# A change to a kernel

A Trainium2 kernel in raw Bass. Each change is traced through the code before it is run; then its result is given, and at the end why.

## The inputs

From the reference program:

~~~python
D_MODEL = 1024
BATCH = 1
SEQ = 1024
DEPTH = 1
GRID_W = 64
CTX_LEN = 256
N_HEADS = 8
N_KV_HEADS = 2
HEAD_DIM = 128
Q_PER_KV = N_HEADS // N_KV_HEADS
ATTN_WIDTH = N_HEADS * HEAD_DIM
KV_WIDTH = N_KV_HEADS * HEAD_DIM
WINDOW = 128
BLOCK = 128
ROPE_THETA = 10000.0
D_RNN = D_MODEL
N_LRU_BLOCKS = 16
LRU_BLOCK = D_RNN // N_LRU_BLOCKS
LRU_C = 8.0
LRU_CONV_W = 4
LRU_CONV_LEFT = 2
N_DIRS = 2
D_FF = 3 * D_MODEL
FFN_CONV_W = 3
N_MOD = 6
EPS = 1e-6
NEG_INF = -1e30
IN_SPLITS = (D_RNN, D_RNN, ATTN_WIDTH, KV_WIDTH, KV_WIDTH, D_MODEL, D_MODEL)
D_IN = sum(IN_SPLITS)
kernel_name = 'hybrid_rglru_swa_convffn_prefix_dit'
_drawn_inputs = setup_inputs
def setup_inputs(seed: int = 0) -> dict:
    key = jax.random.key(seed)
    ks = jax.random.split(key, 32)
    def nrm(k, shape, scale):
        return jax.random.normal(k, shape, jnp.float32) * scale
    u = jax.random.uniform(ks[14], (DEPTH, N_DIRS, D_RNN), jnp.float32, 0.9, 0.999)
    a0 = u ** (1.0 / LRU_C)
    return {
        'x': nrm(ks[0], (BATCH, SEQ, D_MODEL), 1.0),
        'c': nrm(ks[1], (BATCH, D_MODEL), 1.0),
        'ctx': nrm(ks[2], (BATCH, CTX_LEN, D_MODEL), 1.0),
        'c_ctx': nrm(ks[3], (D_MODEL,), 1.0),
        'w_mod': nrm(ks[4], (DEPTH, D_MODEL, N_MOD * D_MODEL), 0.5 * D_MODEL ** -0.5),
        'b_mod': nrm(ks[5], (DEPTH, N_MOD * D_MODEL), 0.02),
        'norm1_w': 1.0 + nrm(ks[6], (DEPTH, D_MODEL), 0.02),
        'w_in': nrm(ks[7], (DEPTH, D_MODEL, D_IN), D_MODEL ** -0.5),
        'lru_conv_w': nrm(ks[8], (DEPTH, LRU_CONV_W, D_RNN), LRU_CONV_W ** -0.5),
        'lru_conv_b': nrm(ks[9], (DEPTH, D_RNN), 0.02),
        'gate_a_w': nrm(ks[10], (DEPTH, N_DIRS, N_LRU_BLOCKS, LRU_BLOCK, LRU_BLOCK), LRU_BLOCK ** -0.5),
        'gate_a_b': nrm(ks[11], (DEPTH, N_DIRS, D_RNN), 0.02),
        'gate_x_w': nrm(ks[12], (DEPTH, N_DIRS, N_LRU_BLOCKS, LRU_BLOCK, LRU_BLOCK), LRU_BLOCK ** -0.5),
        'gate_x_b': nrm(ks[13], (DEPTH, N_DIRS, D_RNN), 0.02),
        'lru_lambda': jnp.log(a0) - jnp.log1p(-a0),
        'sink_logit': nrm(ks[15], (DEPTH, N_HEADS), 0.5),
        'w_o_rnn': nrm(ks[16], (DEPTH, D_RNN, D_MODEL), D_RNN ** -0.5),
        'w_o_attn': nrm(ks[17], (DEPTH, ATTN_WIDTH, D_MODEL), ATTN_WIDTH ** -0.5),
        'w_out': nrm(ks[18], (DEPTH, D_MODEL, D_MODEL), D_MODEL ** -0.5),
        'norm2_w': 1.0 + nrm(ks[19], (DEPTH, D_MODEL), 0.02),
        'w_up': nrm(ks[20], (DEPTH, D_MODEL, 2 * D_FF), D_MODEL ** -0.5),
        'ffn_conv_w': nrm(ks[21], (DEPTH, FFN_CONV_W, 2 * D_FF), FFN_CONV_W ** -0.5),
        'ffn_conv_b': nrm(ks[22], (DEPTH, 2 * D_FF), 0.02),
        'w_down': nrm(ks[23], (DEPTH, D_FF, D_MODEL), D_FF ** -0.5),
        'final_norm_w': 1.0 + nrm(ks[24], (D_MODEL,), 0.02),
    }
def setup_inputs(seed=0):
    import zlib
    import numpy as np
    out = dict(_drawn_inputs(seed))
    spreads = {}
    factors = {'ctx': 2.918,
     'norm1_w': 6.571,
     'gate_a_b': 21.744,
     'gate_x_b': 8.0,
     'sink_logit': 8.0,
     'norm2_w': 8.0,
     'ffn_conv_b': 8.0,
     'final_norm_w': 8.028}
    for name, (base, spread) in spreads.items():
        noise = np.random.default_rng([zlib.crc32(name.encode()), seed]).standard_normal(out[name].shape)
        drawn = base * np.exp(spread * noise) if base else spread * noise
        out[name] = __import__('jax').numpy.asarray(drawn.astype(out[name].dtype))
    for name, factor in factors.items():
        out[name] = (out[name] * factor).astype(out[name].dtype)
    return out
~~~

## The kernel

This version passes the check below. Parts that the changes do not touch are left out, as marked.

~~~python
import numpy as np
import concourse.bass as bass
from concourse import mybir
from contextlib import ExitStack
P = 128
D_MODEL, SEQ, CTX = 1024, 1024, 256
GRID_W, N_HEADS, HEAD_DIM, N_KV = 64, 8, 128, 2
Q_PER_KV = N_HEADS // N_KV
KV_WIDTH = N_KV * HEAD_DIM
D_FF = 3 * D_MODEL
LRU_C, N_MOD = 8.0, 6
EPS, NEG = 1e-6, -1e30
ROPE_THETA = 10000.0
KC = D_MODEL // P
# ... lines 15 to 17 left out
HALF = 512
# ... lines 19 to 25 left out
COL_R, COL_RG, COL_Q = 0, D_MODEL, 2 * D_MODEL
COL_K = 3 * D_MODEL
COL_V = COL_K + KV_WIDTH
COL_GA = COL_V + KV_WIDTH
COL_GB = COL_GA + D_MODEL
C_LAM, C_N1, C_BMOD, C_LCW, C_LCB = 0, 16, 24, 72, 104
# ... lines 32 to 38 stand in the diff
A_S1, A_S2, A_Q, A_S4, A_S5 = 15, 31, 41, 49, 65
A_ST2 = 73
def rope_tables():
    half = HEAD_DIM // 2
    inv = (np.float32(ROPE_THETA) ** (-np.arange(0, half, 2, dtype=np.float32) / np.float32(half))).astype(np.float32)
    row = np.repeat(np.arange(SEQ // GRID_W), GRID_W).astype(np.float32)
    col = np.tile(np.arange(GRID_W), SEQ // GRID_W).astype(np.float32)
    cos, sin = np.zeros((P, SEQ), np.float32), np.zeros((P, SEQ), np.float32)
    for axis, pos in enumerate((row, col)):
# ... lines 48 to 55 left out
    before = np.where(k >= q, 0.0, NEG).astype(np.float32)
    after = np.where(k <= q, 0.0, NEG).astype(np.float32)
    return np.stack([before, after], 1)
def build(nc, D, out):
    f32, f32r, bf16 = mybir.dt.float32, mybir.dt.float32r, mybir.dt.bfloat16
    ALU, ACT, AX = mybir.AluOpType, mybir.ActivationFunctionType, mybir.AxisListType
    ds = bass.ds
    mult, add, sub = ALU.mult, ALU.add, ALU.subtract
    SCALE = float(HEAD_DIM) ** -0.5
    CONST = 16512
    RING = CONST + 6144
    HX = RING + 6 * 4096
    B = HX + 65536
    at = {}
    def sb(name, off, shape, dt=f32):
        at[name] = (off, off + (2 if dt == bf16 else 4) * int(np.prod(shape[1:])))
        assert at[name][1] <= 229368, name
        return nc.alloc_sbuf_tensor_at(name, shape, dt, offset=off)
# ... lines 74 to 105 left out
    wst = [sb(f"wst{s}", RING + 4096 * s, [P, KC, P]) for s in range(2)]
    whi2 = sb("whi_both", RING + 8192, [P, 2, KC, P], f32r)
    wlo2 = sb("wlo_both", RING + 16384, [P, 2, KC, P], f32r)
    whi = [whi2[:, s, :, :] for s in range(2)]
    wlo = [wlo2[:, s, :, :] for s in range(2)]
# ... lines 111 to 133 left out
    Y = sb("Y", B, [P, KC, SEQ])
    s1 = B + 32768
    sr = [sb(f"sr{d}", s1 + 5120 * d, [P, ALL]) for d in range(2)]
    si = [sb(f"si{d}", s1 + 10240 + 5120 * d, [P, ALL]) for d in range(2)]
    aa = [sb(f"aa{d}", s1 + 20480 + 5120 * d, [P, ALL]) for d in range(2)]
    qq = [sb(f"qq{d}", s1 + 30720 + 5120 * d, [P, ALL]) for d in range(2)]
    gst = sb("gst", s1 + 40960, [P, 4, P])
    ghi = sb("ghi", s1 + 43008, [P, 4, P], f32r)
    glo = sb("glo", s1 + 45056, [P, 4, P], f32r)
    xc = [sb("xc0", s1 + 47104, [P, ALL]), sb("xc1", s1 + 62464, [P, ALL])]
    xch = sb("xch", s1 + 52224, [P, ALL], f32r)
    xcl = sb("xcl", s1 + 57344, [P, ALL], f32r)
# ... lines 146 to 151 stand in the diff
    khi = sb("khi", B + 32768, [P, N_KV, ALL], f32r)
    klo = sb("klo", B + 43008, [P, N_KV, ALL], f32r)
    vf = sb("vf", B + 53248, [P, TT, KV_WIDTH])
    vc_hi = sb("vc_hi", B + 63488, [P, CTX // P, KV_WIDTH], f32r)
    vc_lo = sb("vc_lo", B + 65536, [P, CTX // P, KV_WIDTH], f32r)
    vl_hi = sb("vl_hi", B + 67584, [P, 3, P], f32r)
# ... lines 158 to 210 left out
    ga_d = nc.dram_tensor("ga_scratch", [KC, P, SEQ], f32).ap()
    x1_d = nc.dram_tensor("x1_scratch", [KC, P, SEQ], f32).ap()
    fa_d = nc.dram_tensor("ffn_gate_scratch", [FC, P, SEQ], f32).ap()
    fv_d = nc.dram_tensor("ffn_value_scratch", [FC, P, SEQ], f32).ap()
    ctx = ExitStack()
    with ctx:
        acc = [ctx.enter_context(nc.psum_tensor(f"acc{s}", [P, SEQ], f32)) for s in range(2)]
        gp = ctx.enter_context(nc.psum_tensor("gp", [P, 4 * HALF], f32))
        names = """c_loaded c_T c_col par_loaded par_T par_col c_sig silu_ready lru_e lru_w consts_set sq_done rms_done
# ... lines 220 to 227 stand in the diff
        S = {n: ctx.enter_context(nc.semaphore(n)) for n in names}
        LATER = {
            "t_sum": ("x_scaled", 8), "t_hi": ("x_shifted", 8), "t_lo": ("raw_T", 8), "plain_full": ("xT_copied",
            8), "fac_hi_s": ("sq_done", 10), "fac_ready": ("rms_done", 10), "wsum_done": ("xn_done", 10), "up_full":
            ("xn_T", 10), "p1_done": ("modT_done", 1), "u2_done": ("modrow_done", 8), "uu_done": ("hx_hi_c", 8),
            "c22_done": ("hx_lo_c", 8), "c21_done": ("hx_hi_x", 8), "c12_done": ("hx_lo_x", 8), "c11_done":
# ... lines 234 to 243 left out
        w_loaded = [ctx.enter_context(nc.semaphore(f"w_loaded{s}")) for s in range(2)]
        xT_stored = [ctx.enter_context(nc.semaphore(f"xT_stored{s}")) for s in range(2)]
        acc_read = [ctx.enter_context(nc.semaphore(f"acc_read{s}")) for s in range(2)]
        k_swap = [ctx.enter_context(nc.semaphore(f"k_swap{s}")) for s in range(2)]
        t1_stored = [ctx.enter_context(nc.semaphore(f"t1_stored{s}")) for s in range(2)]
# ... lines 249 to 264 left out
        def full(eng, a0, per=0, i=0):
            wait(eng, S["acc_full"], a0 + 1 + per * i)
        def slot_read(eng, a0, per=0, i=0):
            wait(eng, acc_read[a0 % 2], a0 // 2 + 1 + per // 2 * i)
        def later(c, n):
            return not isinstance(c, int) or c >= n
# ... lines 271 to 326 left out
        def _(sp):
# ... lines 328 to 361 left out
            def load_w(src, n0, kc=KC, per=0, i=0):
                if n0 >= 2:
                    wait(sp, S["w_ready"], n0 - 1 + per * i)
                sp.dma_start(wst[n0 % 2][:, 0:kc, :], src).then_inc(w_loaded[n0 % 2], 16)
# ... lines 366 to 391 left out
            sp.dma_start(cosA[:, :], D["rope_cos"]).then_inc(S["rope_loaded"], 16)
            sp.dma_start(sinA[:, :], D["rope_sin"]).then_inc(S["rope_loaded"], 16)
# ... lines 394 to 401 left out
            def load_gates(c, waits):
                if waits is not None:
                    wait(sp, S["g_ready"], waits)
                for b in range(2):
                    for q, name in ((0, "gate_a_w"), (2, "gate_x_w")):
# ... lines 407 to 409 left out
                        else:
                            blk = src[:, ds(2 * c + b, 1), :, :].rearrange("k o d m -> k (o d) m")
# ... lines 412 to 414 left out
            def chunk_step(i, e, j):
                if later(i, 2):
                    load_w(col(w_in, COL_R, i), w_chunk(e, 0), per=6, i=j)
                    load_w(col(w_in, COL_GA, i), w_chunk(e, 1), per=6, i=j)
                    load_w(col(w_in, COL_RG, i), w_chunk(e, 2), per=6, i=j)
                else:
                    load_w(col(w_in, COL_R, i), W_S1 + 2)
                    load_w(col(w_in, COL_RG, i), W_S1 + 3)
                load_gates(i, i)
# ... lines 424 to 430 stand in the diff
            for m in range(2):
                load_w(col(w_or, 0, m), W_S2 + 2 + m)
            for h in range(2):
                sp.wait_ge(ga_stored[h], 16 * (KC - 2))
            with sp.Fori(1, KC // 2) as i:
                for s in range(2):
                    load_w(col(w_or, P * s, 2 * i), W_S2 + 2 + s, per=2, i=i)
# ... lines 438 to 440 left out
            full(sp, A_S2 + 9)
            sp.dma_start(cosQ[:, :], D["rope_cos"]).then_inc(S["rope_loaded"], 16)
            sp.dma_start(sinQ[:, :], D["rope_sin"]).then_inc(S["rope_loaded"], 16)
            sp.wait_ge(S["ksv_stored"], 16 * 3)
            sp.dma_start(kff[:, :, :], k_d.rearrange("h p n -> p h n")).then_inc(S["kf_load"], 16)
            sp.dma_start(vf[:, :, :], v_d).then_inc(S["kv_loaded"], 16)
# ... lines 447 to 449 left out
            def load_t1(m, s):
                sp.dma_start(t1[s][:, :], t1_d[m] if isinstance(m, int) else
                             t1_d.rearrange("k p n -> p k n")[:, ds(m, 1), :].rearrange("p o n -> p (o n)"))\
                    .then_inc(t1_loaded[s], 16)
            for s in range(2):
                load_w(col(w_in, COL_GB, s), W_S4 + 2 * s)
                load_w(col(w_oa, 0, s), W_S4 + 2 * s + 1)
                if s == 0:
                    sp.wait_ge(S["o_read"], N_KV * XT)
                    for e in range(2):
                        sp.wait_ge(t1_stored[e], 16 * KC // 2)
# ... lines 461 to 500 left out
            sp.wait_ge(S["w_ready"], W_S6 + 4)
# ... lines 502 to 509 left out
            def load_dn(n):
# ... lines 511 to 513 left out
                sp.dma_start(wst[n % 2][:, 0:PK, :], w_dn[:, PK * q:PK * (q + 1), P * m:P * (m + 1)]).then_inc(dn_loaded[n % 2], 16)
# ... lines 515 to 596 left out
        def _(pool):
            def ones_of(k):
                return ones[:, :].rearrange("p (o n) -> p o n", o=1).to_broadcast([P, k, P])
            def split_w(n0, kc=KC, last_use=None, per=0, i=0):
                s = n0 % 2
                wait(pool, w_loaded[s], 16 * (n0 // 2 + 1) + 16 * (per // 2) * i)
                if last_use is not None:
                    full(pool, last_use, per, i)
                nc.gpsimd.tensor_tensor(whi[s][:, 0:kc, :], wst[s][:, 0:kc, :], ones_of(kc), mult).then_inc(S["w_hi"], 1)
                pool.wait_ge(S["w_hi"], n0 + 1 + per * i)
                nc.gpsimd.tensor_tensor(wlo[s][:, 0:kc, :], wst[s][:, 0:kc, :], whi[s][:, 0:kc, :], sub)\
                    .then_inc(S["w_ready"], 1)
            nc.gpsimd.memset(ones[:, :], 1.0).then_inc(S["consts_set"], 1)
            nc.gpsimd.memset(epsc[:, :], EPS).then_inc(S["consts_set"], 1)
            def low_w(n):
                pool.wait_ge(S["w_hi"], n + 1)
                nc.gpsimd.tensor_tensor(wlo[n % 2][:, :, :], wst[n % 2][:, :, :], whi[n % 2][:, :, :], sub)\
                    .then_inc(S["w_ready"], 1)
# ... lines 615 to 630 left out
            def split_gates(c):
                wait(pool, S["g_loaded"], 64 * c + 64)
                if not isinstance(c, int) or c > 0:
                    wait(pool, S["gate_full"], 4 * c)
                nc.gpsimd.tensor_tensor(ghi[:, :, :], gst[:, :, :], ones_of(4), mult).then_inc(S["g_hi_s"], 1)
                pool.wait_ge(S["g_hi_s"], c + 1)
                nc.gpsimd.tensor_tensor(glo[:, :, :], gst[:, :, :], ghi[:, :, :], sub).then_inc(S["g_ready"], 1)
            def gated_input(c, e):
                pool.wait_ge(S["gate_read"], 4 * c + 3)
                nc.gpsimd.tensor_tensor(si[0][:, :], si[0][:, :], xc[e][:, :], mult).then_inc(S["ix_done"], 1)
                pool.wait_ge(S["gate_read"], 4 * c + 4)
                nc.gpsimd.tensor_tensor(si[1][:, 0:SEQ], si[1][:, 0:SEQ], xc[e][:, CTX:], mult).then_inc(S["ix_done"], 1)
                nc.gpsimd.tensor_tensor(si[1][:, SEQ:], si[1][:, SEQ:], xc[e][:, 0:CTX], mult).then_inc(S["ix_done"], 1)
            split_gates(0)
            split_w(W_S1 + 2, last_use=A_S1)
            split_w(W_S1 + 3, last_use=A_S1 + 1)
            def split_after(sem, value, n0, j):
                wait(pool, S[sem], value)
                split_w(n0, per=6, i=j)
            def chunk_step(i, e, j):
                if later(i, 2):
                    split_after("acc_full", A_S1 + 2 * i, w_chunk(e, 1), j)
                    split_after("acc_full", A_S1 + 1 + 2 * i, w_chunk(e, 2), j)
                gated_input(i - 1, 1 - e)
                split_gates(i)
                if later(i, 2):
                    split_after("ga_full", 2 * i - 2, w_chunk(e, 3), j)
                else:
                    split_w(W_S1 + 4, last_use=A_S1 + 2)
# ... lines 660 to 669 stand in the diff
                split_w(W_S2 + 3, last_use=A_S2 + 1, per=2, i=i)
            with pool.Fori(1, KC // 2) as i:
                split_w(W_Q, last_use=A_Q - 2, per=2, i=i)
                split_w(W_Q + 1, last_use=A_Q - 1, per=2, i=i)
            pool.wait_ge(S["kv_loaded"], 16)
            nc.gpsimd.tensor_scalar(vc_hi[:, :, :], vf[:, 0:2, :], 1.0, None, mult).then_inc(S["vc_s"], 1)
            pool.wait_ge(S["vc_s"], 1)
            nc.gpsimd.tensor_tensor(vc_lo[:, :, :], vf[:, 0:2, :], vc_hi[:, :, :], sub).then_inc(S["vc_s"], 1)
            def split_queries(n, kh, u):
                if not isinstance(u, int) or u > 0:
                    wait(pool, S["s_full"], 4 * u)
                cols = slice(P * n, P * n + P) if isinstance(n, int) else ds(n * P, P)
# ... lines 682 to 685 left out
                nc.gpsimd.tensor_tensor(q_lo[:, :, :], q, q_hi[:, :, :], sub).then_inc(S["q_s"], 1)
            def split_values(n, kh, u):
# ... lines 688 to 691 left out
                v = vf[:, t:t + nl, P * kh:P * (kh + 1)] if isinstance(t, int) else vf[:, ds(t, nl), P * kh:P * (kh + 1)]
# ... lines 693 to 695 left out
                nc.gpsimd.tensor_tensor(vl_lo[:, lo:3, :], v, vl_hi[:, lo:3, :], sub).then_inc(S["v_s"], 1)
# ... lines 697 to 705 left out
            def step(n, kh, u, before):
                if isinstance(u, int) and u < N_KV:
                    pool.wait_ge(S["q_rope"], Q_PER_KV * (u + 1))
# ... lines 709 to 725 left out
            for m in range(KC):
                if m < KC - 2:
                    split_w(W_S5 + m + 2, last_use=A_S5 + m)
                else:
                    split_w(W_S6 + m - (KC - 2), last_use=A_S5 + m)
                if m < KC - 1:
                    add_square(m)
            for c in range(2):
                pool.wait_ge(S["plain_full"], AT["plain_full"] + c + 1)
                split_w(W_S6 + 2 + c)
        @block.tensor
        def _(pe):
            mm = nc.tensor.matmul
            def three(out_ap, w_h, w_l, x_h, x_l, first, last):
                mm(out_ap, w_h, x_h, start=first, stop=False)
                mm(out_ap, w_h, x_l, start=False, stop=False)
                return mm(out_ap, w_l, x_h, start=False, stop=last)
            def weights(n0, per=0, i=0):
# ... lines 744 to 754 stand in the diff
                for k in range(kc):
                    if callable(paced):
                        paced(k)
                    elif paced is not None:
                        pe.wait_ge(S[paced], k + 1)
                    last = three(o, whi[s][:, k, :], wlo[s][:, k, :], x_h[:, k, HALF * h:HALF * h + width],
                                 x_l[:, k, HALF * h:HALF * h + width], k == 0, k == kc - 1)
                return last
            def product(a0, n0, x_h, x_l, kc=KC, per=0, i=0, paced=None):
                weights(n0, per, i)
                slot_free(a0, per, i)
                half(a0, n0, 0, x_h, x_l, kc, paced=paced)
                half(a0, n0, 1, x_h, x_l, kc).then_inc(S["acc_full"], 1)
            pe.wait_ge(S["c_loaded"], 16 * 3)
            nc.tensor.transpose(acc[0][:, HALF:HALF + 2 * KC], crow[:, :], ident[0:2 * KC, 0:2 * KC]).then_inc(S["c_T"], 1)
            for t in range(KC):
                pe.wait_ge(wm_loaded[t], 16)
                pe.wait_ge(S["silu_ready"], 2)
                for b in range(4):
                    last = mm(gp[0:2, HALF * b:HALF * (b + 1)], silu2[:, t, :], wmod[t][:, HALF * b:HALF * (b + 1)],
# ... lines 775 to 783 left out
                if t == 2:
# ... lines 785 to 787 left out
                    nc.tensor.transpose(acc[0][:, 256:384], prow[2][:, :], ident[:, :]).then_inc(S["par_T"], 1)
# ... lines 789 to 811 left out
            for n in range(KC):
# ... lines 813 to 815 left out
                half(A_RC + n, W_RC + n, 0, hc_hi, hc_lo, width=CTX, paced="hx_lo_c" if n == 0 else None)\
                    .then_inc(S["acc_full"], 1)
# ... lines 818 to 820 left out
            for t in range(TT):
# ... lines 822 to 831 left out
                if t % 4 == 3 or t == TT - 1:
                    last.then_inc(S["acc_full"], 1)
            for kh in range(N_KV):
                product(A_K + 2 * kh, W_K + kh, hx_hi, hx_lo)
                slot_free(A_K + 2 * kh + 1)
                half(A_K + 2 * kh + 1, W_K + kh, 0, hc_hi, hc_lo, width=CTX).then_inc(S["acc_full"], 1)
            def gate(c, q):
# ... lines 839 to 841 left out
                if not (isinstance(c, int) and c == 0 and q == 0):
                    pe.wait_ge(S["gate_read"], 4 * c + q)
# ... lines 844 to 847 left out
                last.then_inc(S["gate_full"], 1)
# ... lines 849 to 857 left out
            def merge_gate_half(i, n0, h):
                if later(i, 3) or h:
                    pe.wait_ge(S["ga_read"], 2 * i - 4 + h)
# ... lines 861 to 864 left out
            def chunk_step(i, e, j):
                n_r, n_ga, n_rg = (w_chunk(e, q) for q in range(3)) if later(i, 2) else (W_S1 + 2, None, W_S1 + 3)
                per = 6 if later(i, 2) else 0
                gate(i - 1, 0)
                weights(n_r, per, j)
                slot_free(A_S1, 2, i)
                half(A_S1, n_r, 0, hx_hi, hx_lo)
                gate(i - 1, 1)
                half(A_S1, n_r, 1, hx_hi, hx_lo).then_inc(S["acc_full"], 1)
                gate(i - 1, 2)
                if n_ga is not None:
                    weights(n_ga, per, j)
# ... lines 877 to 879 left out
                weights(n_rg, per, j)
                slot_free(A_S1 + 1, 2, i)
# ... lines 882 to 884 left out
                half(A_S1 + 1, n_rg, 1, hx_hi, hx_lo).then_inc(S["acc_full"], 1)
            pairs(pe, chunk_step)
            for j in range(2):
                gate(KC - 1, 2 * j)
                weights(W_S2 + j)
                slot_free(A_S2 + j)
# ... lines 891 to 901 stand in the diff
            pe.wait_ge(S["mask_b"], 2)
            pe.wait_ge(S["k_lo_s"], 1)
            pe.wait_ge(S["vc_s"], 2)
            def score(n, kh, u, h):
                if h == 0:
                    pe.wait_ge(S["q_s"], 2 * u + 2)
                pair = gp[:, 1024 * (h % 2):1024 * (h % 2) + 1024]
# ... lines 909 to 914 left out
                def keys(t, c, width):
                    return t[:, kh, c:c + width] if isinstance(c, int) else t[:, kh, ds(c, width)]
# ... lines 917 to 923 left out
                three(pair[:, 512:768], q_hi[:, h, :], q_lo[:, h, :], keys(khi, 0, CTX), keys(klo, 0, CTX), True, True)\
                    .then_inc(S["s_full"], 1)
# ... lines 926 to 990 left out
            half(A_S5 + 7, W_S5 + 7, 1, hx_hi, hx_lo).then_inc(S["acc_full"], 1)
# ... lines 992 to 996 left out
            for h in range(2):
                pe.wait_ge(S["sq_last"], h + 1)
                mm(stat[h], ones[:, :], sqb[:, HALF * h:HALF * (h + 1)], start=False, stop=True)\
                    .then_inc(S["acc_full" if h else "st_full"], 1)
            def plain(p, c, h):
                n0 = W_S6 + 2 * p + c
                if h == 0:
                    weights(n0)
                row = plain_row(p, c)
# ... lines 1006 to 1078 left out
        def _(act):
            def act_of(o, x, f, **kw):
                return nc.scalar.activation(o, x, f, **kw)
            act.wait_ge(S["c_col"], 1)
            act_of(sgm2[:, :], pcol[:, C_C:C_C + 2 * KC], ACT.Sigmoid).then_inc(S["c_sig"], 1)
            act.wait_ge(S["consts_set"], 2)
            def copy_raw(t):
# ... lines 1086 to 1088 left out
                act_of(xTs[t % 2][:, :, :], gp[:, SEQ:2 * SEQ].rearrange("p (k n) -> p k n", k=KC), ACT.Copy).then_inc(S["xT_copied"], 1)
# ... lines 1090 to 1106 left out
            act_of(mrow[0:2, :], gp[0:2, :], ACT.Copy).then_inc(S["modrow_copied"], 1)
            def high_w(n0, last_use=None):
                act.wait_ge(w_loaded[n0 % 2], 16 * (n0 // 2 + 1))
                if last_use is not None:
                    full(act, last_use)
                act_of(whi[n0 % 2][:, :, :], wst[n0 % 2][:, :, :], ACT.Copy).then_inc(S["w_hi"], 1)
# ... lines 1113 to 1124 left out
            for n in range(KC):
# ... lines 1126 to 1136 left out
                act_of(hx_hi[:, :, P * n:P * (n + 1)], mtmp[n % 2][:, :, :], ACT.Copy).then_inc(S["hx_hi_x"], 1)
            act.wait_ge(S["hx_lo_x"], KC)
            for j in range(3):
                full(act, A_V + j)
                nt = min(4, TT - 4 * j)
                act_of(vout[:, 4 * j:4 * j + nt, :], acc[(A_V + j) % 2][:, 0:KV_WIDTH * nt].rearrange("p (t n) -> p t n", t=nt),
                       ACT.Copy).then_inc(acc_read[(A_V + j) % 2], 1)
# ... lines 1144 to 1148 left out
            for kh in range(N_KV):
# ... lines 1150 to 1152 left out
                act_of(kf[:, :], acc[A_K % 2][:, :], ACT.Copy).then_inc(acc_read[A_K % 2], 1)
# ... lines 1154 to 1157 left out
                act_of(kout[kh][:, 0:CTX], acc[1 - A_K % 2][:, 0:CTX], ACT.Copy).then_inc(acc_read[1 - A_K % 2], 1)
# ... lines 1159 to 1161 left out
            def centre(c, e):
# ... lines 1163 to 1166 left out
                elif later(c, 2):
                    act.wait_ge(S["ix_done"], 3 * c - 3)
# ... lines 1169 to 1173 left out
                act_of(xc[e][:, 0:CTX], src, ACT.Copy).then_inc(S["xc_centre"], 1)
# ... lines 1175 to 1177 left out
            def gate_sigmoid(c, q):
                d, is_r = q % 2, q < 2
                act.wait_ge(S["gate_full"], 4 * c + q + 1)
                if not (isinstance(c, int) and c == 0):
                    act.wait_ge(S["m_done" if is_r else "b_done"], 2 * c - 1 + d)
                dst, base = (sr[d], C_GAB) if is_r else (si[d], C_GXB)
                act_of(dst[:, :], gp[:, 0:ALL], ACT.Sigmoid, bias=colat(pcol, base + KC * d, c)).then_inc(S["gate_read"], 1)
            def decays(c):
                if not (isinstance(c, int) and c == 0):
                    act.wait_ge(S["y_done"], 2 * c)
                for d in range(2):
                    act.wait_ge(S["gate_read"], 4 * c + 1 + d)
                    act_of(aa[d][:, :], sr[d][:, :], ACT.Exp, scale=colat(decay[:, 0, :], KC * d, c)).then_inc(S["ex_done"], 1)
                    act.wait_ge(S["ex_done"], 2 * c + d + 1)
                    act_of(qq[d][:, :], aa[d][:, :], ACT.Square).then_inc(S["sq2_done"], 1)
                    act_of(sr[d][:, :], sr[d][:, :], ACT.Tanh, scale=colat(decay[:, 1, :], KC * d, c)).then_inc(S["th_done"], 1)
            def roots(c):
                for d in range(2):
                    act.wait_ge(S["m_done"], 2 * c + d + 1)
                    act_of(qq[d][:, :], qq[d][:, :], ACT.Sqrt).then_inc(S["root_done"], 1)
            def gelu(c):
                full(act, A_S1 + 1, 2, c)
                dst = Y[:, c, :] if isinstance(c, int) else Y[:, ds(c, 1), :].rearrange("p o n -> p (o n)")
                act_of(dst, acc[0][:, :], ACT.Gelu_apprx_tanh).then_inc(acc_read[0], 1)
# ... lines 1202 to 1205 left out
            def merge_gate_half(i, h):
                act.wait_ge(S["ga_full"], 2 * i - 3 + h)
                if later(i, 3):
                    act.wait_ge(ga_stored[h], 16 * (i - 2))
                act_of(sgh[h][:, :], gate_bank, ACT.Sigmoid).then_inc(S["ga_read"], 1)
                act.wait_ge(S["ga_read"], 2 * i - 3 + h)
                row = ga_d[i, :, HALF * h:HALF * (h + 1)] if isinstance(i, int) else \
                    ga_d.rearrange("k p n -> p k n")[:, ds(i, 1), HALF * h:HALF * (h + 1)].rearrange("p o n -> p (o n)")
                act.dma_start(row, sgh[h][:, :]).then_inc(ga_stored[h], 16)
            def chunk_step(i, e, j):
                gate_sigmoid(i - 1, 0)
                gate_sigmoid(i - 1, 1)
                centre(i, e)
                gate_sigmoid(i - 1, 2)
                if later(i, 2):
                    merge_gate_half(i, 0)
                gate_sigmoid(i - 1, 3)
                decays(i - 1)
                roots(i - 1)
                gelu(i)
# ... lines 1226 to 1264 stand in the diff
            def query_pair(i):
                for s in range(2):
                    full(act, A_Q + s, 2, i)
                    if not (isinstance(i, int) and i == 0 and s == 0):
                        act.wait_ge(S["q_rope"], 2 * i + s)
                    e = (A_Q + s) % 2
                    act_of(qf[:, :], acc[e][:, :], ACT.Copy).then_inc(acc_read[e], 1)
                    slot_read(act, A_Q + s, 2, i)
                    for q in range(4):
                        act.dma_start(qs[32 * q:32 * q + 32, :], qf[32 * (q ^ 1):32 * (q ^ 1) + 32, :])\
                            .then_inc(S["q_swap"], 16)
            for e in range(2):
                act.wait_ge(t1_stored[e], 16 * KC // 2)
# ... lines 1278 to 1281 left out
            act_of(khi[:, :, :], kff[:, :, :], ACT.Copy).then_inc(S["k_hi_s"], 1)
            query_pair(KC // 2 - 1)
            def exp_head(n, kh, u, h):
                edge = is_edge(n)
                act.wait_ge(S["s_neg"], 4 * u + h + 1)
                if not (isinstance(u, int) and u < 2):
                    act.wait_ge(S["o_full"], u - 1)
                if isinstance(u, int) and u == 1 and h == 0:
                    act.wait_ge(S["q_rope"], N_HEADS)
# ... lines 1291 to 1293 left out
            def high_block(n, kh, u, j):
# ... lines 1295 to 1300 left out
                else:
                    act.wait_ge(S["k_lo_s"], 1)
                act_of(pt_hi[:, kb, :], pt_bank(j), ACT.Copy).then_inc(S["pt_hi_s"], 1)
# ... lines 1304 to 1350 left out
            for h in range(2):
# ... lines 1352 to 1355 left out
                part = slice(HALF * h, HALF * (h + 1))
                act_of(sqb[:, part], yq[:, KC - 1, part], ACT.Square).then_inc(S["sq_last"], 1)
            for h in range(2):
                part = slice(HALF * h, HALF * (h + 1))
# ... lines 1360 to 1363 left out
                act_of(rstd[:, part], acc[A_ST2 % 2][:, part], ACT.Sqrt, scale=1.0 / D_MODEL, bias=epsc[:, 0:1])\
                    .then_inc(acc_read[A_ST2 % 2] if h else S["st_root"], 1)
# ... lines 1366 to 1370 left out
            def block_high(blk, src, sums):
                act.wait_ge(S["t_sum"], AT["t_sum"] + sums)
                act_of(blk[0][:, :, :], src, ACT.Copy).then_inc(S["t_hi"], 1)
# ... lines 1374 to 1381 left out
            def fac_high(e, i, f):
# ... lines 1383 to 1391 left out
                act_of(fac_hi[f][:, :, :], fac_source(e, f), ACT.Copy).then_inc(S["fac_hi_s"], 1)
# ... lines 1393 to 1395 left out
            act_of(uv[:, :], plain_row(0, 1), ACT.Copy).then_inc(S["v_raw"], 1)
# ... lines 1397 to 1405 left out
            act_of(uv[:, :], plain_row(1, 1), ACT.Copy).then_inc(S["v_raw"], 1)
# ... lines 1407 to 1491 left out
        def _(dve):
# ... lines 1493 to 1504 left out
            v.tensor_copy(pcol[:, C_C:C_C + 2 * KC], acc[0][:, HALF:HALF + 2 * KC]).then_inc(S["c_col"], 1)
# ... lines 1506 to 1519 left out
            v.tensor_copy(pcol[:, 0:112], acc[0][:, 0:112]).then_inc(S["par_col"], 1)
            v.tensor_copy(pcol[:, 352:368], acc[0][:, 112:128]).then_inc(S["par_col"], 1)
            v.tensor_copy(pcol[:, 112:200], acc[0][:, 128:216]).then_inc(S["par_col"], 1)
            v.tensor_copy(pcol[:, 224:352], acc[0][:, 256:384]).then_inc(S["par_col"], 1)
# ... lines 1524 to 1554 left out
            for k in range(KC):
# ... lines 1556 to 1558 left out
                v.tensor_tensor(hc_lo[:, k, :], m, hc_hi[:, k, :], sub).then_inc(S["hx_lo_c"], 1)
# ... lines 1560 to 1603 left out
            dve.wait_ge(S["rope_loaded"], 32)
# ... lines 1605 to 1615 left out
            def split_conv(c, e):
                slot_read(dve, A_S1, 2, c)
                if not (isinstance(c, int) and c == 0):
                    dve.wait_ge(S["gate_full"], 4 * c)
                v.tensor_copy(xch[:, :], xc[e][:, :]).then_inc(S["xc_hi"], 1)
                dve.wait_ge(S["xc_hi"], c + 1)
                v.tensor_tensor(xcl[:, :], xc[e][:, :], xch[:, :], sub).then_inc(S["xc_lo"], 1)
            def radicands(c):
                for d in range(2):
                    dve.wait_ge(S["sq2_done"], 2 * c + d + 1)
                    dve.wait_ge(S["th_done"], 2 * c + d + 1)
                    v.scalar_tensor_tensor(out=qq[d][:, :], in0=qq[d][:, :], scalar=1.0, in1=sr[d][:, :], op0=add, op1=mult)\
                        .then_inc(S["m_done"], 1)
            def recur(c):
                for d in range(2):
                    dve.wait_ge(S["root_done"], 2 * c + d + 1)
                    dve.wait_ge(S["ix_done"], 3 * c + 2 * d + 1)
                    v.tensor_tensor(qq[d][:, :], qq[d][:, :], si[d][:, :], mult).then_inc(S["b_done"], 1)
                    dve.wait_ge(S["b_done"], 2 * c + d + 1)
                    whole = slice(0, ALL) if d == 0 else slice(ALL - 1, None, -1)
                    v.tensor_tensor_scan(aa[d][:, whole], aa[d][:, whole], qq[d][:, whole], 0.0, mult, add)\
                        .then_inc(S["scan_done"], 1)
                dve.wait_ge(S["scan_done"], 2 * c + 2)
                v.tensor_tensor(aa[0][:, CTX:], aa[0][:, CTX:], aa[1][:, 0:SEQ], add).then_inc(S["y_done"], 1)
                dve.wait_ge(S["y_done"], 2 * c + 1)
                slot_read(dve, A_S1 + 1, 2, c)
                v.tensor_tensor(chunk(Y, c), aa[0][:, CTX:], chunk(Y, c), mult).then_inc(S["y_done"], 1)
# ... lines 1643 to 1645 left out
            v.tensor_tensor(rest[:, :, :], gp[:, 0:8 * KC].rearrange("p (j e) -> p j e", e=2)[:, :, 0].rearrange("p (a k) -> p a k", a=4),
# ... lines 1647 to 1649 left out
                                        op0=add, op1=mult))
            def chunk_step(i, e, j):
                if later(i, 2):
                    recur(i - 2)
                convolve(i, e)
                split_conv(i, e)
# ... lines 1656 to 1670 stand in the diff
                    dve.wait_ge(t1_stored[s], 16 * i)
                else:
# ... lines 1673 to 1679 stand in the diff
                for s in range(2):
                    gated_branch(2 * i + s, s, i)
            def rotate_queries(i, meanwhile=None):
                for s in range(2):
                    h = 2 * i + s
                    slot_read(dve, A_Q + s, 2, i)
                    yh = chunk(yq, h)
                    v.tensor_tensor(yh, qf[:, :], cosQ[:, :], mult).then_inc(S["q_cos"], 1)
                    if meanwhile and s == 1:
                        meanwhile()
                    dve.wait_ge(S["q_swap"], 64 * h + 64)
                    v.tensor_tensor(qs[:, :], qs[:, :], sinQ[:, :], mult).then_inc(S["q_sin"], 1)
                    dve.wait_ge(S["q_cos"], h + 1)
# ... lines 1693 to 1700 stand in the diff
            dve.wait_ge(S["k_hi_s"], 1)
            v.tensor_tensor(klo[:, :, :], kff[:, :, :], khi[:, :, :], sub).then_inc(S["k_lo_s"], 1)
            v.tensor_copy(ident_b[:, :], ident[:, :]).then_inc(S["mask_b"], 1)
            v.tensor_copy(masks_b[:, :, :], masks[:, :, :]).then_inc(S["mask_b"], 1)
            def maxima(n, kh, u, h):
                pair = gp[:, 1024 * (h % 2):1024 * (h % 2) + 1024]
                dve.wait_ge(S["s_full"], 4 * u + h + 1)
                lo = 256 if is_edge(n) else 128
                v.reduce_max(smax[:, kh, h:h + 1], pair[:, lo:768], AX.X).then_inc(S["s_max"], 1)
                dve.wait_ge(S["s_max"], 4 * u + h + 1)
                hd = Q_PER_KV * kh + h
                v.tensor_scalar(negm[:, kh, h:h + 1], smax[:, kh, h:h + 1], -SCALE, nsink[:, hd:hd + 1], mult, ALU.min)\
                    .then_inc(S["s_neg"], 1)
            rotate_queries(KC // 2 - 1, lambda: [maxima(0, 0, 0, h) for h in range(2)])
            def denominators(n, kh, u):
                dve.wait_ge(S["s_neg"], 4 * u + 4)
# ... lines 1717 to 1753 left out
            def merge(m, s, i=0):
                slot_read(dve, A_S4 + 2 * s, 4, i)
                full(dve, A_S4 + 2 * s + 1, 4, i)
                v.tensor_tensor(sg[s][:, :], acc[0][:, :], sg[s][:, :], mult).then_inc(acc_read[0], 1)
                slot_read(dve, A_S4 + 2 * s + 1, 4, i)
                dve.wait_ge(t1_loaded[s], 16 * i + 16)
                v.tensor_tensor(chunk(yq, m), sg[s][:, :], t1[s][:, :], add).then_inc(S["merged"], 1)
# ... lines 1761 to 1772 left out
            for m in range(KC):
                slot, last = (A_S5 + m) % 2, m == KC - 1
                dve.wait_ge(xr_loaded[m % 2], 16 * (m // 2 + 1))
                for h in range(2 if last else 1):
# ... lines 1777 to 1780 left out
                    part = slice(HALF * h, HALF * (h + 1)) if last else slice(0, SEQ)
                    v.scalar_tensor_tensor(out=yq[:, m, part], in0=acc[slot][:, part], scalar=rest[:, 0, m:m + 1],
                                           in1=xres[m % 2][:, part], op0=mult, op1=add)\
                        .then_inc(S["x1_part"] if last and h == 0 else acc_read[slot], 1)
            link(v.tensor_tensor(sh_diff[:, :], rest[:, 1, KQ:], rest[:, 1, 0:KQ], sub))
            def normed(h, k):
                part = slice(HALF * h, HALF * (h + 1))
                v.scalar_tensor_tensor(out=yq[:, k, part], in0=yq[:, k, part], scalar=a2col[:, k:k + 1],
                                       in1=rstd[:, part], op0=mult, op1=mult).then_inc(S["n2_a"], 1)
            def normed_low(h, k):
                part = slice(HALF * h, HALF * (h + 1))
                x_h, x_l = x_block[(k // KQ, h)]
                dve.wait_ge(S["n2_hi"], KC * h + k + 1)
                v.scalar_tensor_tensor(out=x_l[:, k % KQ, :], in0=yq[:, k, part], scalar=rest[:, 1, k:k + 1],
                                       in1=x_h[:, k % KQ, :], op0=add, op1=sub).then_inc(S["n2_lo"], 1)
            for h in range(2):
                part = slice(HALF * h, HALF * (h + 1))
# ... lines 1798 to 1801 left out
                v.reciprocal(rstd[:, part], rstd[:, part]).then_inc(S["st_rstd"], 1)
# ... lines 1803 to 1814 left out
            for k in range(KQ):
                v.tensor_tensor(t1f[:, k, :], yq[:, k, HALF:SEQ], yq[:, k, 0:HALF], sub).then_inc(S["t_sum"], 1)
            for k in range(KQ):
                dve.wait_ge(S["t_sum"], AT["t_sum"] + k + 1)
                v.scalar_tensor_tensor(out=t2f[:, k, :], in0=yq[:, k + KQ, HALF:SEQ], scalar=rest[:, 1, k + KQ:k + KQ + 1],
                                       in1=t1f[:, k, :], op0=add, op1=sub).then_inc(S["t_sum"], 1)
# ... lines 1821 to 1825 left out
            def block_low(blk, src, count):
                dve.wait_ge(S["t_hi"], AT["t_hi"] + count)
                v.tensor_tensor(blk[1][:, :, :], src, blk[0][:, :, :], sub).then_inc(S["t_lo"], 1)
            for k in range(KQ):
                v.scalar_tensor_tensor(out=t3f[:, k, :], in0=yq[:, k + KQ, HALF:SEQ], scalar=sh_diff[:, k:k + 1],
                                       in1=yq[:, k, HALF:SEQ], op0=add, op1=sub).then_inc(S["t_sum"], 1)
# ... lines 1832 to 1843 left out
            def weight_sums(e, i):
# ... lines 1845 to 1851 left out
                v.tensor_tensor(wsum[2][:, :, :], g0, v0, sub).then_inc(S["wsum_done"], 1)
# ... lines 1853 to 2003 left out
    arrays.update(ident=np.eye(P, dtype=np.float32), masks=window_masks(), rope_cos=cos, rope_sin=sin)
# ... lines 2005 to 2009 left out
~~~

## The check

Each version is built for the chip and then run in the instruction-level simulator with its race detector on. The run must end, and the outputs must be finite and agree with the reference within bounds. A version can fail by a data race, a semaphore race, a deadlock, NaN or inf, wrong values, a read of memory that it has not written, or a refusal by the build. The simulator fills memory that was never written with NaN and refuses most reads of bytes that still belong to an earlier tile. The race detector takes semaphore waits and drains, with what follows from them, as order. Queue order serves between TensorE's matmuls and transposes, except in the row-tile case below; on another engine it does not order a compute instruction's write after an earlier compute instruction's read, whatever the distance. It also counts as data races, when nothing orders them, two engines on one PSUM bank and 32-partition quadrant, reads included; two matmuls from different row tiles of one tiling mode into one bank and quadrant; and two Pool instructions in which different Q7 cores both read or both write the same 16 partitions, the cores being counted from each operand's start partition. A wait on an engine's compute instruction covers its earlier compute instructions. Most reads of SBUF or PSUM bytes last written under another tensor's name are refused, padding included.

## Change 1, to the kernel above

~~~diff
--- before.py
+++ after.py
@@ -32,7 +32,6 @@
 C_GAB, C_GXB, C_N2, C_FCB, C_C, C_CCTX = 112, 128, 144, 152, 200, 208
 C_FCW = 224
 N_COL = C_FCW + 3 * 2 * FC
-NORM_ON_POOL = (2, 5, 7)
 W_RC, W_V, W_K = 0, 8, 10
 W_S1, W_S2, W_Q, W_S4, W_S5, W_S6 = 12, 34, 44, 52, 68, 76
 A_RC, A_V, A_K = 0, 8, 11
@@ -146,6 +145,11 @@
     sgh = [sb(f"sgh{h}", s1 + 67584 + 2048 * h, [P, HALF]) for h in range(2)]
     y_hi = sb("y_hi", B + 32768, [P, KC, SEQ], f32r)
     y_lo = sb("y_lo", B + 65536, [P, KC, SEQ], f32r)
+    r_at = [B + 106496, B + 110592, s1 + 47104, s1 + 67584, s1 + 52224, s1 + 57344, s1 + 40960, s1 + 20480]
+    r_hi = [sb(f"r_hi{k}", r_at[k], [P, SEQ], f32r) for k in range(KC)]
+    r_lo = [sb(f"r_lo{k}", B + 4096 * k, [P, SEQ], f32r) for k in range(KC)]
+    ra = [sb(f"ra{s}", s1 + 4096 * s, [P, SEQ]) for s in range(2)]
+    rt = [sb(f"rt{s}", s1 + 10240 + 4096 * s, [P, SEQ]) for s in range(2)]
     sg = [sb(f"sg{s}", B + 98304 + 4096 * s, [P, SEQ]) for s in range(2)]
     t1 = [sb(f"t1_{s}", B + 106496 + 4096 * s, [P, SEQ]) for s in range(2)]
     yq = sb("yq", B, [P, N_HEADS, SEQ])
@@ -220,8 +224,7 @@
         xn_done raw_T xn_T xT_copied xnT_copied x_scaled x_shifted modrow_done modrow_copied modT_done
         hx_hi_c hx_lo_c hx_hi_x hx_lo_x mod_ready acc_full k_rope ksv_stored ctx_centre rest_acc rest_sum
         rest_ready w_hi w_ready g_loaded g_zero g_hi_s g_ready xc_centre xc_ready xc_hi xc_lo gate_full
-        gate_read ix_done ex_done th_done sq2_done m_done root_done b_done scan_done y_done y_hi_s y_lo_s
-        y_lo_pool q_swap q_cos q_sin q_rope kv_loaded rope_loaded k_hi_s k_lo_s vc_s s_full s_max s_neg
+        gate_read ix_done ex_done th_done sq2_done m_done root_done b_done scan_done y_done y_hi_s y_lo_s q_swap q_cos q_sin q_rope kv_loaded rope_loaded k_hi_s k_lo_s vc_s s_full s_max s_neg
         s_exp s_es s_rden n_act n_pool n_dve mask_b pt_full pt_hi_s pt_lo_s o_full o_read mg_hi mg_lo
         sqx_done ssx_done st_full st_root st_rstd x1_half x1_part sq_last n2_a n2_hi n2_lo
         z_hi_s z_lo_s merged q_s v_s x1_head x1_last f_centre f_conv f_gelu x1_loaded v_raw passed_sp passed_pool fn_loaded o_T o_sq o_rms o_done dve_link kf_load ga_full ga_read""".split()
@@ -424,7 +427,7 @@
             pairs(sp, chunk_step)
             def load_sg(m, s, i):
                 slot_read(sp, A_S2 + s, 2, i)
-                sp.dma_start(sg[s][:, :], ga_d.rearrange("k p n -> p k n")[:, ds(m, 1), :].rearrange("p o n -> p (o n)"))\
+                sp.dma_start(ra[s][:, :], ga_d.rearrange("k p n -> p k n")[:, ds(m, 1), :].rearrange("p o n -> p (o n)"))\
                     .then_inc(sg_loaded[s], 16)
             for m in range(2):
                 load_w(col(w_in, COL_GA, m), W_S2 + m)
@@ -660,10 +663,7 @@
             pairs(pool, chunk_step)
             split_w(W_S2 + 1, last_use=A_S1 + 15)
             gated_input(KC - 1, 1)
-            split_w(W_S2 + 2, last_use=A_S2)
-            for k in NORM_ON_POOL:
-                pool.wait_ge(S["y_hi_s"], k + 1)
-                nc.gpsimd.tensor_tensor(y_lo[:, k, :], Y[:, k, :], y_hi[:, k, :], sub).then_inc(S["y_lo_pool"], 1)
+            pool.wait_ge(S["w_ready"], W_S2 + 3)
             split_w(W_S2 + 3, last_use=A_S2 + 1)
             with pool.Fori(1, KC // 2 + 1) as i:
                 split_w(W_S2 + 2, last_use=A_S2, per=2, i=i)
@@ -744,11 +744,6 @@
                 pe.wait_ge(S["w_ready"], n0 + 1 + per * i)
             def slot_free(a0, per=0, i=0):
                 slot_read(pe, a0 - 2, per, i)
-            def split_by_two(by_pool, by_vector, k, h=0):
-                if k in NORM_ON_POOL:
-                    pe.wait_ge(S[by_pool], len(NORM_ON_POOL) * h + NORM_ON_POOL.index(k) + 1)
-                else:
-                    pe.wait_ge(S[by_vector], (KC - len(NORM_ON_POOL)) * h + k + 1 - sum(q < k for q in NORM_ON_POOL))
             def half(a0, n0, h, x_h, x_l, kc=KC, width=HALF, paced=None):
                 s = n0 % 2
                 o = acc[a0 % 2][:, HALF * h:HALF * h + width]
@@ -891,11 +886,35 @@
                 half(A_S2 + j, W_S2 + j, 0, hx_hi, hx_lo)
                 gate(KC - 1, 2 * j + 1)
                 half(A_S2 + j, W_S2 + j, 1, hx_hi, hx_lo).then_inc(S["acc_full"], 1)
-            product(A_S2 + 2, W_S2 + 2, y_hi, y_lo, paced=lambda k: split_by_two("y_lo_pool", "y_lo_s", k))
-            product(A_S2 + 3, W_S2 + 3, y_hi, y_lo)
+            def branch_part(row, n0, k, h):
+                part = slice(HALF * h, HALF * (h + 1))
+                return three(row[:, part], whi[n0 % 2][:, k, :], wlo[n0 % 2][:, k, :], r_hi[k][:, part], r_lo[k][:, part],
+                             k == 0, k == KC - 1)
+            first_rows = [gp[:, SEQ * m:SEQ * (m + 1)] for m in range(2)]
+            pe.wait_ge(S["gate_read"], 4 * KC)
+            pe.wait_ge(S["ga_read"], 2 * (KC - 2))
+            for m in range(2):
+                weights(W_S2 + 2 + m)
+                for k in range(KC - 1):
+                    if m == 0:
+                        pe.wait_ge(S["y_lo_s"], k + 1)
+                    for h in range(2):
+                        branch_part(first_rows[m], W_S2 + 2 + m, k, h)
+            pe.wait_ge(S["y_lo_s"], KC)
+            for m in range(2):
+                for h in range(2):
+                    last = branch_part(first_rows[m], W_S2 + 2 + m, KC - 1, h)
+                last.then_inc(S["acc_full"], 1)
+            def branch(a0, n0, i):
+                weights(n0, 2, i)
+                slot_free(a0, 2, i)
+                for h in range(2):
+                    for k in range(KC):
+                        last = branch_part(acc[a0 % 2], n0, k, h)
+                last.then_inc(S["acc_full"], 1)
             with pe.Fori(1, KC // 2) as i:
-                product(A_S2 + 2, W_S2 + 2, y_hi, y_lo, per=2, i=i)
-                product(A_S2 + 3, W_S2 + 3, y_hi, y_lo, per=2, i=i)
+                branch(A_S2 + 2, W_S2 + 2, i)
+                branch(A_S2 + 3, W_S2 + 3, i)
             with pe.Fori(0, KC // 2) as i:
                 product(A_Q, W_Q, hx_hi, hx_lo, per=2, i=i)
                 product(A_Q + 1, W_Q + 1, hx_hi, hx_lo, per=2, i=i)
@@ -1226,39 +1245,45 @@
                 if later(i, 2):
                     merge_gate_half(i, 1)
             pairs(act, chunk_step)
-            for q in range(4):
-                gate_sigmoid(KC - 1, q)
-            decays(KC - 1)
-            roots(KC - 1)
             def high(dst, src, sem, c):
                 act_of(dst[:, c, :], src[:, c, :], ACT.Copy).then_inc(S[sem], 1)
+            def high_row(c):
+                act_of(r_hi[c][:, :], Y[:, c, :], ACT.Copy).then_inc(S["y_hi_s"], 1)
             def merge_gate(a0, m, s, before):
                 full(act, a0, 2, m)
                 if before is not None:
                     act.wait_ge(*before)
                 act_of(sg[s][:, :], acc[1][:, :], ACT.Sigmoid).then_inc(acc_read[1], 1)
-            act.wait_ge(S["ix_done"], 3 * KC)
+            gate_sigmoid(KC - 1, 0)
+            gate_sigmoid(KC - 1, 1)
+            act.wait_ge(S["y_done"], 2 * KC - 2)
+            high_row(0)
+            high_row(1)
+            gate_sigmoid(KC - 1, 2)
+            act.wait_ge(S["ix_done"], 3 * KC - 3)
+            high_row(2)
             for h in range(2):
                 act.wait_ge(ga_stored[h], 16 * (KC - 2))
+            high_row(3)
+            act.wait_ge(w_loaded[W_S2 % 2], 16 * ((W_S2 + 2) // 2 + 1))
+            full(act, A_S2)
+            act.wait_ge(S["w_ready"], W_S2 + 2)
+            act_of(whi[W_S2 % 2][:, :, :], wst[W_S2 % 2][:, :, :], ACT.Copy).then_inc(S["w_hi"], 1)
+            gate_sigmoid(KC - 1, 3)
+            decays(KC - 1)
+            roots(KC - 1)
+            act.wait_ge(S["m_done"], 2 * KC)
             for m in range(2):
                 full(act, A_S2 + m)
                 e = (A_S2 + m) % 2
-                act_of(sg[m][:, :], acc[e][:, :], ACT.Sigmoid).then_inc(acc_read[e], 1)
-            act.wait_ge(S["y_done"], 2 * KC - 2)
-            act.wait_ge(S["m_done"], 2 * KC)
-            for c in range(2):
-                high(y_hi, Y, "y_hi_s", c)
-            act.wait_ge(S["b_done"], 2 * KC)
-            for c in range(2, 5):
-                high(y_hi, Y, "y_hi_s", c)
+                act_of(ra[m][:, :], acc[e][:, :], ACT.Sigmoid).then_inc(acc_read[e], 1)
             act.wait_ge(S["y_done"], 2 * KC)
-            for c in range(5, KC):
-                high(y_hi, Y, "y_hi_s", c)
+            high_row(KC - 1)
             def store_t1(m, s, a0, per=0, i=0):
                 slot_read(act, a0, per, i)
                 act.dma_start(t1_d[m] if isinstance(m, int) else
                               t1_d.rearrange("k p n -> p k n")[:, ds(m, 1), :].rearrange("p o n -> p (o n)"),
-                              t1[s][:, :]).then_inc(t1_stored[s], 16)
+                              rt[s][:, :]).then_inc(t1_stored[s], 16)
             with act.Fori(0, KC // 2) as i:
                 for s in range(2):
                     store_t1(2 * i + s, s, A_S2 + 2 + s, 2, i)
@@ -1656,15 +1681,25 @@
                 radicands(i - 1)
             pairs(dve, chunk_step)
             recur(KC - 2)
+            def low_row(c):
+                dve.wait_ge(S["y_hi_s"], c + 1)
+                v.tensor_tensor(r_lo[c][:, :], Y[:, c, :], r_hi[c][:, :], sub).then_inc(S["y_lo_s"], 1)
+            dve.wait_ge(S["y_done"], 2 * KC - 2)
+            for c in range(4):
+                low_row(c)
+            dve.wait_ge(S["w_hi"], W_S2 + 3)
+            v.tensor_tensor(wlo[W_S2 % 2][:, :, :], wst[W_S2 % 2][:, :, :], whi[W_S2 % 2][:, :, :], sub).then_inc(S["w_ready"], 1)
+            dve.wait_ge(S["gate_full"], 4 * KC)
+            for c in range(4, KC - 1):
+                v.tensor_copy(r_hi[c][:, :], Y[:, c, :]).then_inc(S["y_hi_s"], 1)
+            for c in range(4, KC - 1):
+                low_row(c)
             radicands(KC - 1)
             recur(KC - 1)
+            low_row(KC - 1)
             def low(dst, src, hi, hi_sem, lo_sem, c):
                 dve.wait_ge(S[hi_sem], c + 1)
                 v.tensor_tensor(dst[:, c, :], src[:, c, :], hi[:, c, :], sub).then_inc(S[lo_sem], 1)
-            dve.wait_ge(S["y_done"], 2 * KC)
-            for c in range(KC):
-                if c not in NORM_ON_POOL:
-                    low(y_lo, Y, y_hi, "y_hi_s", "y_lo_s", c)
             def gated_branch(m, s, i=0):
                 if later(m, 2):
                     dve.wait_ge(sg_loaded[s], 16 * i)
@@ -1673,7 +1708,8 @@
                     slot_read(dve, A_S2 + s)
                 full(dve, A_S2 + 2 + s, 2, i)
                 e = (A_S2 + s) % 2
-                v.tensor_tensor(t1[s][:, :], acc[e][:, :], sg[s][:, :], mult).then_inc(acc_read[e], 1)
+                row = acc[e][:, :] if later(m, 2) else gp[:, SEQ * m:SEQ * (m + 1)]
+                v.tensor_tensor(rt[s][:, :], row, ra[s][:, :], mult).then_inc(acc_read[e], 1)
             for s in range(2):
                 gated_branch(s, s)
             with dve.Fori(1, KC // 2) as i:
@@ -1693,8 +1729,7 @@
                     dve.wait_ge(S["q_sin"], h + 1)
                     v.tensor_tensor(yh, yh, qs[:, :], add).then_inc(S["q_rope"], 1)
             dve.wait_ge(S["rope_loaded"], 64)
-            dve.wait_ge(S["y_lo_s"], KC - len(NORM_ON_POOL))
-            dve.wait_ge(S["y_lo_pool"], len(NORM_ON_POOL))
+            dve.wait_ge(S["y_lo_s"], KC)
             rotate_queries(0)
             with dve.Fori(1, KC // 2 - 1) as i:
                 rotate_queries(i)
~~~

### Trace

1. Hunks in order.
- `NORM_ON_POOL` goes.
- New SBUF names: `r_hi[k]` at scattered offsets, `r_lo[k]` over `Y` row k, `ra` over `sr`, `rt` over `si`.
- Semaphore `y_lo_pool` goes.
- SP loads gate rows into `ra[s]`.
- Pool drops split 36 and its low rows, and waits `w_ready`.
- PE drops `split_by_two`. Rows 0 and 1 of the branch accumulate in `gp`; later rows use `branch`.
- ACT makes high rows 0 to 3 and 7, `whi` of 36, and sigmoids into `ra`, and stores `rt`.
- DVE makes all low rows, high rows 4 to 6, and `wlo` of 36.
- `gated_branch` uses `gp`, `ra`, `rt`. `rotate_queries` is preceded by `y_lo_s` 8.

2. Map, relative to s1 = B+32768: sr 0..10240, si ..20480, aa ..30720, qq ..40960, gst ..43008, ghi ..45056, glo ..47104, xc0 ..52224, xch ..57344, xcl ..62464, xc1 ..67584, sgh ..71680. High rows: 0 at 73728, 1 at 77824, 2 on xc0, 3 on sgh, 4 on xch, 5 on xcl, 6 on gst+ghi (exactly 4096 bytes), 7 on aa0. Row 1 ends at B+114688. B = 112768, so the end is 227456, below 229368 by 1912 bytes.

3. Can ACT overwrite live bytes in rows 0 to 3? Rows 0 and 1 follow `act.wait_ge(S["y_done"], 2 * KC - 2)`, 14. No printed S1 buffer lies past 71680; tensors in the left-out allocation lines cannot be judged. Row 2 needs the xc0 readers of chunk 6 gone. DVE's `split_conv(6)` precedes y_done 14, and Pool's `gated_input(6, 0)` ends at ix_done 21 = `3 * KC - 3`, which is waited. Row 3 waits `ga_stored[h]` 96, which is six stores each for i = 2..7.

4. DVE rows 4 to 6 follow `dve.wait_ge(S["gate_full"], 4 * KC)`, 32, the last gate of chunk 7. That ends PE's reads of xch, xcl and ghi. The gates depended on `g_ready` and `xc_lo` (that PE wait is in left-out lines), hence on Pool's reads of gst and ghi and on DVE's own read of xch. Queue order alone would not cover DVE's write after its own read, but this chain does.

5. Row 7 sits on aa0. ACT waits y_done 16, incremented by the `Y` product that last reads `aa[0]`. aa1 begins at 25600, beyond the row's end at 24576.

6. `r_lo[c]` overwrites `Y[:, c, :]` in place. Does another reader of that row remain? The high copy is finished by `dve.wait_ge(S["y_hi_s"], c + 1)`. The subtraction reads and writes identical elements, so no partial overlap arises. Thereafter PE reads under the `r_lo` name only, and every row was written under that name. Row 7 is written by `recur(7)` before its split.

7. Is `y_hi_s` met by unordered increments? ACT gives 1 to 4. DVE has waited for 4 in `low_row(3)` before giving 5 to 7. ACT's eighth follows y_done 16, after DVE waited for 7. All eight `y_lo_s` increments are DVE's, so PE's k+1 and 8 are exact, and each carries its high row by transitivity.

8. Weight 36, slot 0. ACT waits w_loaded[0] = 16*19, acc_full 32 (product 34 finished) and w_ready 36 (Pool finished 35), then raises w_hi to 37. DVE waits 37 and raises w_ready to 37. Pool waits w_ready 37 before split 37, whose w_hi is 38. SP's load of 38 waits 35+2 = 37, after both readers of `wst[0]`. The increments are a chain.

9. Deadlock over the tail? ACT's gate reads 29 and 30 need only PE gates and m_done 13, 14 from `radicands(6)`. y_done 14 comes from `recur(6)`, whose inputs are from the last chunk step. Gate read 31 needs b_done 13. PE then does gate(7,2), product 35 and gate(7,3). acc_full 32 is already reachable, because gate(7,1) needs gate_read 29. DVE gets y_hi_s 4, w_hi 37 and gate_full 32, then runs `radicands(7)` once ACT's `decays(7)` has run. ACT's `roots(7)` follows m_done, `recur(7)` follows the roots and Pool's ix_done 24, and ACT's row 7 follows that. Pool's new wait lies after `gated_input(7, 1)`, and DVE gives w_ready 37 before `recur(7)` needs anything from Pool. No cycle.

10. PSUM. PE enters `gp` after gate_read 32 and ga_read 12, six merge gates times two. Row m uses banks 2m and 2m+1 of `gp`, one group per bank, started at k = 0 and ended at k = 7. The Trainium skill's PSUM page says a starting matmul clears bits over its 2 KiB bank only; here the four open groups sit in four different banks. acc_full reaches 34, then 35. DVE reads banks 0, 1 at 34 while PE writes 2, 3: no shared bank. The next `gp` user is `score`, held by q_s, which descends from DVE's later `q_rope`.

11. Accumulator counts. ACT's sigmoid reads give acc_read[1] = 16 and acc_read[0] = 17. DVE waits those, then `gated_branch(0)` and `(1)` give 17 and 18. `branch(33)` at i = 1 waits 31//2+1+1 = 17 and writes acc[1]; at i = 3, 19. The second branch waits 18 and writes acc[0]. Pool's split 38 waits acc_full 34, so whi[0] is idle.

12. `ra` lies in sr. DVE's last sr read is `m_done` 16, which ACT waits; ACT's own Exp and Tanh are covered by `th_done` inside that chain. SP's reload waits acc_read 17 or 18, after the `ra` read. `rt` lies in si, whose last read is before b_done 16, waited in `recur(7)`. Rewrites wait `t1_stored[s]`.

13. Does later data land on `ra` or `rt` too soon? SP loads cosQ, sinQ, kff and vf before the last gated branch is known to end. `ra` and `rt` span 0..18432, inside khi (0..10240) and klo (10240..20480). kff is read for klo after khi is written, so it cannot share khi's bytes; cosQ, sinQ and qf are used after klo is written, so they can share neither. That kff keeps off klo's bytes too is likely, but its line is left out. vf begins at 20480, over row 7, and its load follows acc_full 41, PE's last S2 use. khi itself is written after all `t1_stored` counts. `sg` (65536..73728) crosses row 3 but is written only after S4 products. `t1` over rows 0, 1 is loaded after `t1_stored`.

14. Operands: f32r copies from ACT and DVE, both matmul operands f32r, 512 columns per bank, and DVE takes one PSUM input. Printed lines hold no remaining use of `split_by_two` or `NORM_ON_POOL`.

15. Nothing found fails. The riskiest new access is the in-place `r_lo` over `Y`, closed by `dve.wait_ge(S["y_hi_s"], c + 1)`; next is row 6 over gst and ghi, closed by gate_full 32. What remains is unseen tenants of the bytes at B+106496. The forecast is a pass.

Verdict before the run: it passes the check (chance of passing: 85 in 100).

### Result

The version passed the check. It also gave the right result on a Trainium2 chip.

## Why change 1 passed

A near version failed with a semaphore race:

~~~text
SemaphoreRace: Activation (I-8254) increments semaphore 135:w_hi from 36 to 37 and is not ordered after Pool (I-1332)'s wait for it >= 36, which can be met by Pool (I-1330) (incremented it to 36) and also by this update: on hardware the wait may pass after either.
~~~

From that version to this one:

~~~diff
--- before.py
+++ after.py
@@ -1268,4 +1268,5 @@
             act.wait_ge(w_loaded[W_S2 % 2], 16 * ((W_S2 + 2) // 2 + 1))
             full(act, A_S2)
+            act.wait_ge(S["w_ready"], W_S2 + 2)
             act_of(whi[W_S2 % 2][:, :, :], wst[W_S2 % 2][:, :, :], ACT.Copy).then_inc(S["w_hi"], 1)
             gate_sigmoid(KC - 1, 3)
~~~

The fragile place is the handover of weight splits. Pool splits 35, ACT takes the high half of 36, and all of them count on `w_hi`. In `split_w(W_S2 + 1, last_use=A_S1 + 15)`, Pool raises `w_hi` to 36 and waits for 36 before it computes `wlo[1]` from `whi[1]`.

Directly before the high half of 36, the near version held ACT only by `w_loaded[0]` and acc_full 32. Neither follows Pool's split 35: SP's load of 36 needs w_ready 35, and acc_full 32 marks product 34. ACT's increment could therefore land first. The count would read 36 before Pool's high half was finished, and the wait could pass on it. The message names this pair: Activation I-8254 against Pool's wait I-1332, meant for I-1330. The rule is the message's: an increment that is ordered neither after a wait nor after the increments that the wait counts must not be able to meet it.

`act.wait_ge(S["w_ready"], W_S2 + 2)` waits for 36. Pool gives that count with the low half of 35, issued behind its own wait on `w_hi`. ACT's step to 37 thus follows both. DVE then waits for 37 and raises `w_ready` to 37, and Pool waits for that before split 37, whose high half makes `w_hi` 38. The increments form one chain across the three engines.

The trace in hindsight. The forecast was right. Step 8 decided it: it names ACT's wait for w_ready 36 as "Pool finished 35" and follows the counts to 37 and 38, which is exactly what the near version lacked. Step 15 ranked the `r_lo` overlay and row 6 above this handover, although the near run broke at the handover.



Step 3 left unseen tenants at B+106496 open, and step 4 rested on left-out PE waits for the gates. Step 13 inferred where cosQ, sinQ and kff lie from when they are used. The simulator pass shows that no such overlap or missing order was reported. The chip gave the right result as a separate run.

To carry over. When one item of a counted series moves to another engine, check that its increment is ordered after the previous owner's increment or after that owner's own wait on the same semaphore; a wait on the later "ready" count, as here, gives both.
